# A change to a kernel

A Trainium2 kernel in Tile. Each change is traced through the code before it is run; then its result is given, and at the end why.

## The inputs

From the reference program:

~~~python
D_MODEL = 1024
BATCH = 1
SEQ = 1024
DEPTH = 1
DEC_BATCH = 8
DEC_SEQ = 4
PAST_LEN = 256
PAGE_SIZE = 128
MIX_W = D_MODEL
MLSTM_W = MIX_W // 2
MLSTM_HEADS = 4
MLSTM_DH = MLSTM_W // MLSTM_HEADS
ATTN_W = MIX_W - MLSTM_W
ATTN_HEADS = 8
ATTN_DH = ATTN_W // ATTN_HEADS
DILATED = ((128, 1), (512, 4), (2048, 16))
WINDOW_MAX = 2048
BLK = 128
CONV_W = 4
CHUNK = 64
MEM_LEN = 256
MEM_HEADS = 4
MEM_DH = D_MODEL // MEM_HEADS
D_FF = -(-8 * D_MODEL // (3 * 256)) * 256
EPS = 1e-6
_WIDTHS = (MLSTM_W, MLSTM_W, MLSTM_W, MLSTM_W, MLSTM_HEADS, MLSTM_HEADS, ATTN_W, ATTN_W, ATTN_W)
SPLIT_POINTS = tuple(int(s) for s in np.cumsum(_WIDTHS)[:-1])
N_IN = int(sum(_WIDTHS))
kernel_name = 'hymba_mlstm_dilated_swa_memxattn_step'
_drawn_inputs = setup_inputs
def setup_inputs(seed: int = 0) -> dict:
    key = jax.random.key(seed)
    ks = jax.random.split(key, 32)
    nrm = lambda i, shape, s=1.0: jax.random.normal(ks[i], shape, jnp.float32) * s
    wb = min(WINDOW_MAX, PAST_LEN)
    b_gates = jnp.concatenate([nrm(20, (MLSTM_HEADS,), 0.1),
                               jnp.linspace(3.0, 6.0, MLSTM_HEADS) + nrm(21, (MLSTM_HEADS,), 0.1)])
    return {
        'x_prompt': nrm(0, (BATCH, SEQ, D_MODEL)),
        'x_sample': nrm(1, (DEC_BATCH, DEC_SEQ, D_MODEL)),
        'mem_prompt': nrm(2, (BATCH, MEM_LEN, D_MODEL)),
        'cache_attn_k': nrm(3, (DEC_BATCH, wb, ATTN_HEADS, ATTN_DH)),
        'cache_attn_v': nrm(4, (DEC_BATCH, wb, ATTN_HEADS, ATTN_DH)),
        'cache_mem_k': nrm(5, (DEC_BATCH, MEM_LEN, MEM_HEADS, MEM_DH)),
        'cache_mem_v': nrm(6, (DEC_BATCH, MEM_LEN, MEM_HEADS, MEM_DH)),
        'state_conv': nrm(7, (DEC_BATCH, CONV_W - 1, 2 * MLSTM_W)),
        'state_C': nrm(8, (DEC_BATCH, MLSTM_HEADS, MLSTM_DH, MLSTM_DH), 0.1),
        'state_n': nrm(9, (DEC_BATCH, MLSTM_HEADS, MLSTM_DH), 0.1),
        'state_m': nrm(10, (DEC_BATCH, MLSTM_HEADS)),
        'g_mix': 1.0 + nrm(11, (D_MODEL,), 0.01),
        'w_in': nrm(12, (D_MODEL, N_IN), D_MODEL ** -0.5),
        'conv_w': nrm(13, (CONV_W, 2 * MLSTM_W), CONV_W ** -0.5),
        'conv_b': nrm(14, (2 * MLSTM_W,), 0.01),
        'b_gates': b_gates,
        'g_mh': 1.0 + nrm(15, (MLSTM_W,), 0.01),
        'w_out': nrm(16, (MIX_W, D_MODEL), MIX_W ** -0.5),
        'g_mem': 1.0 + nrm(17, (D_MODEL,), 0.01),
        'w_mk': nrm(18, (D_MODEL, D_MODEL), D_MODEL ** -0.5),
        'w_mv': nrm(19, (D_MODEL, D_MODEL), D_MODEL ** -0.5),
        'g_xattn': 1.0 + nrm(22, (D_MODEL,), 0.01),
        'w_mq': nrm(23, (D_MODEL, D_MODEL), D_MODEL ** -0.5),
        'w_mo': nrm(24, (D_MODEL, D_MODEL), D_MODEL ** -0.5),
        'g_ffn': 1.0 + nrm(25, (D_MODEL,), 0.01),
        'w_gate': nrm(26, (D_MODEL, D_FF), D_MODEL ** -0.5),
        'w_up': nrm(27, (D_MODEL, D_FF), D_MODEL ** -0.5),
        'w_down': nrm(28, (D_FF, D_MODEL), D_FF ** -0.5),
        'g_final': 1.0 + nrm(29, (D_MODEL,), 0.01),
    }
def setup_inputs(seed=0):
    import zlib
    import numpy as np
    out = dict(_drawn_inputs(seed))
    spreads = {}
    factors = {'g_mix': 2.694,
     'g_mh': 8.0,
     'g_mem': 5.748,
     'g_xattn': 8.0,
     'g_ffn': 31.486,
     'g_final': 34.228,
     'conv_b': 6.92}
    for name, (base, spread) in spreads.items():
        noise = np.random.default_rng([zlib.crc32(name.encode()), seed]).standard_normal(out[name].shape)
        drawn = base * np.exp(spread * noise) if base else spread * noise
        out[name] = __import__('jax').numpy.asarray(drawn.astype(out[name].dtype))
    for name, factor in factors.items():
        out[name] = (out[name] * factor).astype(out[name].dtype)
    return out
~~~

## The kernel

This version passes the check below. Parts that the changes do not touch are left out, as marked.

~~~python
import math
from contextlib import ExitStack
import concourse.bass as bass
import concourse.tile as tile
from concourse import bass_utils, mybir
from concourse.masks import make_identity
F32 = mybir.dt.float32
F32R = mybir.dt.float32r
I32 = mybir.dt.int32
AF = mybir.ActivationFunctionType
ALU = mybir.AluOpType
AX = mybir.AxisListType
P = 128
D = 1024
KT = D // P
NP = 1024
NS = 32
T = NP + NS
BL = ((0, 384), (384, 384), (768, 288))
XBL = (BL[2], BL[0], BL[1])
TT = tuple((i * P, P) for i in range(8)) + ((NP, NS),)
# ... lines 22 to 27 stand in the diff
C_CW, C_CB, C_GMH = 40, 72, 80
NCOLS = 84
class Arena:
    def __init__(self, ap, n):
        self.ap, self.free = ap, [(0, n)]
    def take(self, n, top=False):
        order = range(len(self.free))
        for i in reversed(order) if top else order:
            off, size = self.free[i]
            if size >= n:
                at = off + size - n if top else off
                rest = [(off, at - off), (at + n, off + size - at - n)]
                self.free[i:i + 1] = [r for r in rest if r[1]]
                return Buf(self, at, n)
        return None
    def give(self, off, n):
        out = []
        for o, s in sorted(self.free + [(off, n)]):
            if out and out[-1][0] + out[-1][1] == o:
                out[-1] = (out[-1][0], out[-1][1] + s)
            else:
                out.append((o, s))
        self.free = out
class Buf:
    def __init__(self, arena, off, n):
        self.arena, self.off, self.n = arena, off, n
        self.ap = arena.ap[:, off:off + n]
    def __getitem__(self, key):
        return self.ap[key]
    def view(self, **dims):
        names = list(dims)
        return self.ap.rearrange(f"p ({' '.join(names)}) -> p {' '.join(names)}", **dims)
    def drop(self):
        self.arena.give(self.off, self.n)
class Zone:
    def __init__(self, *arenas):
        self.arenas = list(arenas)
    def take(self, n, top=False):
        for a in self.arenas:
            if b := a.take(n, top):
                return b
        raise MemoryError(f"{n} of {[a.free for a in self.arenas]}")
class Parts:
    def __init__(self, zone, k, n):
        self.bufs = [(zone.take(n), zone.take(n)) for _ in range(k)]
    def hi(self, k, s=slice(None)):
        return self.bufs[k][0][:, s]
    def lo(self, k, s=slice(None)):
        return self.bufs[k][1][:, s]
    def rh(self, k, s=slice(None)):
        return R(self.hi(k, s))
    def rl(self, k, s=slice(None)):
        return R(self.lo(k, s))
    def drop(self):
        for h, l in self.bufs:
            h.drop(), l.drop()
class Ring:
    def __init__(self, items):
        self.items, self.i = list(items), 0
    def next(self):
        x = self.items[self.i % len(self.items)]
        self.i += 1
        return x
    def drop(self):
        for b in self.items:
            b.drop()
def R(ap):
    return ap.bitcast(F32R)
def body(tc, ctx, I, O):
    nc = tc.nc
    pool = ctx.enter_context(tc.tile_pool(name="sb", bufs=1))
# ... lines 99 to 105 stand in the diff
    ar = Zone(arena(pool, NFL, "f_all"))
    gz = Zone(arena(pool, NG, "g_all"))
    xpool = ExitStack()
    ar.arenas.append(arena(xpool.enter_context(tc.tile_pool(name="sbx", bufs=1)), NX + NY - 3 * P, "f_x"))
    padz = arena(xpool.enter_context(tc.tile_pool(name="sbq", bufs=1)), 3 * P, "g_p")
    mixT = dram.tile([P, 8, T], F32, name="mixT")
    x2T = dram.tile([P, 8, T], F32, name="x2T")
    x3T = dram.tile([P, 8, T], F32, name="x3T")
    rowsD = dram.tile([32, 2, P], F32, name="rowsD")
    mkD = dram.tile([P, 8, 256], F32, name="mkD")
    mvD = dram.tile([P, 2, D], F32, name="mvD")
    gbanks = Ring([0, 1, 2])
    mbanks = Ring([3, 4, 5, 6, 7])
    early = []
    def gb():
        return PS[:, early.pop(0) if early else gbanks.next(), :]
    def mb():
        return PS[:, mbanks.next(), :]
    vec, act, pe, gp, sy = nc.vector, nc.scalar, nc.tensor, nc.gpsimd, nc.sync
    ident = ar.take(P)
    make_identity(nc, ident.ap)
    one = ar.take(2)
    vec.memset(one.ap, 1.0)
    cols = ar.take(NCOLS)
    sy.dma_start(cols.ap, I["cols"])
    def col(j):
        return cols[:, j:j + 1]
    srcs = []
    for i in range(4):
        srcs += [I["w_cm"][i, 0], I["w_cm"][i, 1]]
        if i:
            srcs += [I["w_v"][i - 1, 0], I["w_v"][i - 1, 1]]
        srcs += [I["w_cm"][i, j] for j in (2, 3, 4)]
    wmem = len(srcs)
    srcs += [I["w_mk"][j] for j in range(8)]
    srcs += [I["w_mv"][j] for j in range(8)]
# ... lines 142 to 161 stand in the diff
    raws = Ring([ar.take(1056) for _ in range(2)])
    wslots = [tuple(gall[:, o:o + 1024] for o in a) for a in wat]
# ... lines 164 to 175 stand in the diff
        act.copy(R(dst_hi), raw)
        eng.tensor_tensor(R(dst_lo), raw, dst_hi, ALU.subtract)
        return raw
    class W:
        at, sent = 0, 0
    def wload(upto_reader):
        while W.sent < len(srcs) and after[W.sent] < upto_reader:
            split(*wslots[slot_of[W.sent]], srcs[W.sent].rearrange("p k c -> p (k c)"))
            W.sent += 1
    def wtile(j):
        return tuple(R(w).rearrange("p (k c) -> p k c", k=8) for w in wslots[slot_of[j]])
    def weight():
        j = W.at
        wload(j)
        W.at += 1
        return wtile(j)
    def weights(n):
        wload(W.at)
        out = [wtile(j) for j in range(W.at, W.at + n)]
        W.at += n
        assert W.at <= W.sent
        return out
    def weight_pair():
        wload(W.at)
        out = []
        for part in range(2):
            a, b = (wat[slot_of[j]][part] for j in (W.at, W.at + 1))
            lo, step = min(a, b), abs(a - b)
            out.append(R(gall[:, lo:lo + 2 * step]).rearrange("p (a x) -> p a x", a=2))
        W.at += 2
        return tuple((lambda k, v=v: v[:, :, P * k:P * k + P]) for v in out), a < b
    def mm(out, l, r, start, stop):
        pe.matmul(out, l, r, start=start, stop=stop)
    pending = []
    def later(units, fn):
        pending.append([units, fn])
    def tick():
        for p in pending:
            p[0] -= 1
        due = [p for p in pending if p[0] < 0]
        pending[:] = [p for p in pending if p[0] >= 0]
        for _, fn in due:
            fn()
    def flush():
        while pending:
            tick()
    sides = []
    def hook(n=1):
        for _ in range(n):
            while sides:
# ... lines 226 to 233 left out
    def unit(out, w, x, n0, n, K=KT):
        s = slice(n0, n0 + n)
        for k in range(K):
            mm(out, w[0][:, k], x.rh(k, s), k == 0, False)
            mm(out, w[0][:, k], x.rl(k, s), False, False)
            mm(out, w[1][:, k], x.rh(k, s), False, k == K - 1)
    def tunit(out, x, n0, n, w, by_pass=False):
        s = slice(n0, n0 + n)
        passes = [(x.rh, 0), (x.rh, 1), (x.rl, 0)]
        todo = [(k, p) for p in passes for k in range(KT)] if by_pass else [(k, p) for k in range(KT) for p in passes]
# ... lines 244 to 250 left out
        for _ in range(3):
# ... lines 252 to 262 left out
    def rstd(sqs, n, rcol, rbc):
        tiles = [(o, min(P, n - o)) for o in range(0, n, P)]
        full = n // P
        y = None
        def by_token():
            nonlocal y
            pb = PS[:, 7, 504:512]
            v = small.next()
            if n % P:
                vec.memset(v[:, :len(tiles)], 1.0)
            for j, (o, m) in enumerate(tiles):
                for a in sqs:
                    mm(pb[:m, j:j + 1], a[:, o:o + m], one[:, 0:1], a is sqs[0], a is sqs[-1])
            vec.tensor_scalar(v[:, :full], pb[:, :full], 1.0 / D, EPS, ALU.mult, ALU.add)
            if n % P:
                m = n % P
                vec.tensor_scalar(v[:m, full:full + 1], pb[:m, full:full + 1], 1.0 / D, EPS, ALU.mult, ALU.add)
            y = newton(v[:, :len(tiles)], len(tiles))
            if rcol is not None:
                vec.tensor_copy(rcol, y)
        def over_all():
            pb = PS[:, 7, :n]
            for j, (o, m) in enumerate(tiles):
                mm(pb[:, o:o + m], y[:m, j:j + 1].to_broadcast([m, P]), ident[:m, :m], True, True)
            act.copy(rbc, pb)
        return by_token, over_all
    rbc = ar.take(T)
    rcol = ar.take(9)
    phase = []
    def take(n, top=False):
        b = ar.take(n, top)
        phase.append(b)
        return b
# ... lines 296 to 300 left out
    XCH, XT = ((0, 128), (128, 256), (384, 384), (768, 288)), (range(0, 1), range(1, 3), range(3, 6), range(6, 9))
    azs, mzs = Arena(az.ap, az.n), Arena(mz.ap, mz.n)
    xr = [(mzs if c else azs).take(8 * n) for c, (_, n) in enumerate(XCH)]
# ... lines 304 to 313 left out
        n0, n = XCH[c]
        sy.dma_start(xr[c].view(k=8, n=n), I["xT"][:, :, n0:n0 + n])
    xload(0)
    act.activation(one[:, 1:2], one[:, 0:1], AF.Exp)
    for j in range(2):
        raw = raws.next()[:, :1056]
        sy.dma_start(raw, I["w_v0"][:, 1056 * j:1056 * j + 1056])
        hi, lo = (qkz[:, 2112 * a + 1056 * j:2112 * a + 1056 * j + 1056] for a in range(2))
# ... lines 322 to 326 left out
        n0, n = XCH[c]
        parts_in(xr[c].view(k=8, n=n), C_GMIX, n0, n, h1)
# ... lines 329 to 334 left out
        n0, n = XCH[c]
# ... lines 336 to 386 left out
    def gates():
# ... lines 388 to 390 left out
        pb = mb()
# ... lines 392 to 402 left out
        act.activation(e, e, AF.Exp, scale=-1.0)
# ... lines 404 to 421 left out
        t2 = ga.take(8)
# ... lines 423 to 439 left out
        vec.tensor_tensor_scan(mu, u_, u_, mp, op0=ALU.max, op1=ALU.max)
# ... lines 441 to 491 left out
    def attention(i):
# ... lines 493 to 502 left out
        def scores(j):
# ... lines 504 to 507 left out
            last = None
            for o, w in ((0, 384), (384, 256)) if cn == 640 else [(o, min(512, cn - o)) for o in range(0, cn, 512)]:
# ... lines 510 to 516 left out
                last = m
# ... lines 518 to 553 left out
    def conv(j, n0, n, ps, dst):
# ... lines 555 to 573 left out
        th = tmp.next()[:, :n]
        act.activation(th, y, AF.Tanh, scale=0.5)
# ... lines 576 to 631 left out
        pb = mb()
# ... lines 633 to 643 left out
        vec.scalar_tensor_tensor(qwm.view(b=8, x=33)[:, :, 0:32:8], qp[:, sS].rearrange("p (t b) -> p b t", t=4), 0.5,
                                 bcS[:, h, 32:64].rearrange("p (t b) -> p b t", t=4), ALU.mult, ALU.mult)
# ... lines 646 to 681 left out
        for _ in range(5 if h == 3 else 3):
# ... lines 683 to 740 left out
        for t, (n0, n) in enumerate(TT):
# ... lines 742 to 758 left out
        for n0, n in BL:
# ... lines 760 to 834 left out
        M.raw, M.rc, M.rb = z.take(8 * 256), z.take(2), z.take(256)
# ... lines 836 to 841 left out
    def mix_tile(mix, k, n0, n, eng=gp):
# ... lines 843 to 847 left out
    def memory(mixload):
        by_token, over_all = rstd([M.raw[:, :256]], 256, M.rc.ap, M.rb.ap)
# ... lines 850 to 866 left out
        for j in range(4):
            w, inorder = weight_pair()
            s = M.stg.next().view(t=2, a=2, c=P)
            for t in range(2):
                pb = gb()
                src = pb[:, :256].rearrange("p (a c) -> p a c", a=2)
# ... lines 873 to 879 left out
        for _ in mixload:
            pass
    for i in range(4):
        if not i:
            steps = {}
# ... lines 885 to 911 left out
    slot = gz.take(2 * T)
    assert slot.off == wat[WSLOTS][0]
    mix = M.mix = Parts(gz, 7, T)
    def mixload():
        for j, k in enumerate((4, 0, 5, 1, 6, 2)):
            for n0, n in XBL:
                mix_tile(mix, k, n0, n, gp if j < 3 else vec)
                yield
    memory(mixload())
    slot.drop()
    mix.bufs += Parts(gz, 1, T).bufs
    for n0, n in XBL:
        mix_tile(mix, 7, n0, n, vec)
    qkz.drop()
    qpad[1].items[1].drop()
    for b in phase:
        b.drop()
    phase.clear()
    ar.arenas.pop()
    xpool.close()
    gz.arenas.append(arena(ctx.enter_context(tc.tile_pool(name="sbg", bufs=1)), NX, "g_x"))
    xpool = ExitStack()
    gz.arenas.append(arena(xpool.enter_context(tc.tile_pool(name="sby", bufs=1)), NY, "g_y"))
    tmp = Ring([ar.take(512) for _ in range(4)])
    stage = Ring([ar.take(384) for _ in range(4)])
    sqa = ar.take(T)
    def residual(xin, src, spill, xout, g, blocks):
        for k in range(8):
            w = weight()
            for n0, n in blocks:
                pb = gb()
                t = stage.next()[:, :n]
                sy.dma_start(t, src[:, k, n0:n0 + n])
                unit(pb[:, :n], w, xin, n0, n)
                x = tmp.next()[:, :n]
                vec.tensor_tensor(x, pb[:, :n], t, ALU.add)
                gp.dma_start(spill[:, k, n0:n0 + n], x)
                o = slice(n0, n0 + n)
                act.activation(xout.rh(k, o), x, AF.Copy, scale=col(g + k))
                vec.scalar_tensor_tensor(xout.rl(k, o), x, col(g + k), xout.hi(k, o), ALU.mult, ALU.subtract)
                s = sqa[:, n0:n0 + n]
                if k == 0:
                    act.activation(s, x, AF.Square)
                else:
                    act.activation(t, x, AF.Square)
                    gp.tensor_tensor(s, s, t, ALU.add)
        for j, (n0, n) in enumerate(blocks):
            by_token, over_all = rstd([sqa[:, n0:n0 + n]], n, None, rbc[:, n0:n0 + n])
            later(j, by_token), later(j + 1, over_all)
        tick()
    x2 = Parts(gz, 8, T)
    residual(mix, I["xT"], x2T, x2, C_GX, XBL)
    mix.drop()
    stage.drop(), tmp.drop()
# ... lines 966 to 972 stand in the diff
        o = slice(1024 * (j % 2), 1024 * (j % 2) + 1024)
        raw = split(hi[:, o], lo[:, o], src.rearrange("p a b -> p (a b)")[:, o])
        gp.dma_start(out.rearrange("p a b -> p (a b)")[:, o], raw)
    kx = tuple(R(b.view(k=8, m=256)) for b in (kxh, kxl))
    vx = tuple(R(b.view(j=2, c=D)) for b in (vxh, vxl))
    qxm = take(8 * 264).view(k=8, x=264)
# ... lines 979 to 984 stand in the diff
    oo = x2
    pxs = {}
    def xscores(hp, t):
        ps = mb()
        n = slice(P * t, P * t + P)
        for h in range(2):
            o = ps[:, 256 * h:256 * h + 256]
            for e in range(2):
                k = 4 * hp + 2 * h + e
                mm(o, q.rh(k, n), kx[0][:, k], e == 0, False)
                mm(o, q.rh(k, n), kx[1][:, k], False, False)
                mm(o, q.rl(k, n), kx[0][:, k], False, e == 1)
        m, nb, den, rr = (smx.next().ap for _ in range(4))
        vec.tensor_reduce(m, ps.rearrange("p (h m) -> p h m", h=2), AX.X, ALU.max)
        vec.tensor_scalar(nb, m, -1.0 / 16, None, ALU.mult)
        px = pxs[t] = px3.next()
        for h in range(2):
            s = slice(256 * h, 256 * h + 256)
            act.activation(px[:, s], ps[:, s], AF.Exp, bias=nb[:, h:h + 1], scale=1.0 / 16,
                           accum_out=den[:, h:h + 1])
        vec.reciprocal(rr, den)
        for h in range(2):
            s = slice(256 * h, 256 * h + 256)
            vec.tensor_scalar(px[:, s], px[:, s], rr[:, h:h + 1], None, ALU.mult)
    def xturn(t):
        n = slice(P * t, P * t + P)
        px, pb = pxs[t], mb()
# ... lines 1012 to 1014 left out
        for h in range(2):
            act.copy(R(pth[h][:, :, n]), pbv[:, h])
            vec.tensor_tensor(R(ptl[h][:, :, n]), pbv[:, h], pth[h][:, :, n], ALU.subtract)
    def xvalues(hp, n0, np_):
        for h in range(2):
            for e in range(2):
                po = mb()[:, :np_]
                k = 4 * hp + 2 * h + e
                for j in range(2):
                    v = slice(P * k, P * k + P)
                    mm(po, vx[0][:, j, v], R(pth[h][:, j, :np_]), j == 0, False)
                    mm(po, vx[0][:, j, v], R(ptl[h][:, j, :np_]), False, False)
                    mm(po, vx[1][:, j, v], R(pth[h][:, j, :np_]), False, j == 1)
                n = slice(n0, n0 + np_)
                act.copy(oo.rh(k, n), po)
                vec.tensor_tensor(oo.rl(k, n), po, oo.hi(k, n), ALU.subtract)
    def xsample():
        pieces = [("K", b, e) for b in range(8) for e in range(2)] + [("V", b, j) for b in range(8) for j in range(2)]
        tiles = []
        def load(n):
            while len(tiles) < min(n, len(pieces)):
                kind, b, j = pieces[len(tiles)]
# ... lines 1037 to 1043 left out
        for i, (kind, b, e) in enumerate(pieces):
# ... lines 1045 to 1072 left out
        pb = mb()
# ... lines 1074 to 1081 left out
    def wq(k, n0, n):
        m = min(n0 + n, NP) - n0
        w = weight()
        pb = gb()
        unit(pb[:, :n], w, x2, n0, n)
        tick()
        t = tmp.next()[:, :n]
        vec.tensor_tensor(t, pb[:, :n], rbc[:, n0:n0 + n], ALU.mult)
        s = slice(0, m)
        act.copy(q.rh(k, s), t[:, :m])
        vec.tensor_tensor(q.rl(k, s), t[:, :m], q.hi(k, s), ALU.subtract)
# ... lines 1093 to 1106 left out
    for u in range(31):
# ... lines 1108 to 1111 left out
        for g, at in groups:
            if at <= u:
                next(g, None)
        if u == 7:
            xs = xsample()
            next(xs)
        if u == 8:
            sides.append(xs)
        hook(2 if u < 20 else 1)
    drain()
    mbanks = Ring([3, 4, 5, 6, 7])
    for b in (q, kxh, kxl, vxh, vxl, *pXT):
        b.drop()
    for b in phase:
        b.drop()
    phase.clear()
    px3.drop(), tmp.drop()
    tmp, stage = Ring([ar.take(512) for _ in range(4)]), Ring([ar.take(384) for _ in range(4)])
    x3 = Parts(gz, 8, T)
    residual(oo, x2T, x3T, x3, C_GF, BL)
    oo.drop()
    tmp.drop(), stage.drop()
    gz.arenas.pop()
# ... lines 1135 to 1217 stand in the diff
    import numpy as np
    m = _mult(d)
    return np.where(m > 0, 8.0 * np.log(np.maximum(m, 1)), NEG).astype(np.float32)
def layouts(x):
    import numpy as np
    f = {k: np.asarray(v) for k, v in x.items()}
    c = np.ascontiguousarray
    def chan(a):
        return c(a.T.reshape(8, P, -1).transpose(1, 0, 2))
    def wt(w):
        return c(w.reshape(8, P, -1, P).transpose(2, 1, 0, 3))
    def pc(v):
        return v.reshape(-1, P).T
    a = {}
    xs = f["x_sample"].transpose(1, 0, 2).reshape(NS, D)
    a["xT"] = chan(np.concatenate([f["x_prompt"][0], xs], 0))
    a["memT"] = chan(f["mem_prompt"][0])
    w = f["w_in"]
    qm, km, vm, om, gates = w[:, 0:512], w[:, 512:1024], w[:, 1024:1536], w[:, 1536:2048], w[:, 2048:2056]
    qa, ka, va = w[:, 2056:2568], w[:, 2568:3080], w[:, 3080:3592]
    a["w_cm"] = c(np.stack([wt(m) for m in (qa, ka, qm, km, om)], 1))
    a["w_v"] = c(np.stack([wt(m)[1:] for m in (vm, va)], 1))
# ... lines 1240 to 1246 stand in the diff
    a["bg"] = c(np.tile(f["b_gates"].reshape(2, 4).T, (8, 1)))
    a["sconv"] = c(f["state_conv"].reshape(8, 3, 8, P).transpose(3, 2, 1, 0).reshape(P, 192))
    C = np.concatenate([f["state_C"], f["state_n"][..., None]], -1)
    a["state_C"] = c(C.transpose(2, 1, 0, 3))
    a["state_m"] = c(f["state_m"].T)
    a["cacheK"] = c(f["cache_attn_k"].reshape(8, 256, 4, P).transpose(0, 3, 2, 1))
    a["cacheV"] = c(f["cache_attn_v"].reshape(8, 2, P, 512).transpose(0, 2, 1, 3))
    a["memK"] = c(f["cache_mem_k"].reshape(8, 256, 4, 2, P).transpose(0, 3, 4, 2, 1))
    a["memV"] = c(f["cache_mem_v"].reshape(8, 2, P, D))
    a["c_lm"] = _logm(np.arange(P)[:, None] + 896 - np.arange(1024)[None])
    a["c_cm"] = np.where(np.arange(P)[:, None] <= np.arange(P)[None], 0.0, NEG).astype(np.float32)
    tb_t, tb_b = np.arange(NS) // 8, np.arange(NS) % 8
    ok = (tb_b[:, None] == tb_b[None]) & (tb_t[:, None] <= tb_t[None])
    a["c_cs"] = np.where(ok, 0.0, NEG).astype(np.float32)
    a["c_sel"] = (tb_b[:, None] == np.arange(8)[None]).astype(np.float32)
# ... lines 1262 to 1265 left out
    for g in range(2):
        new = _logm(t[:, None] - tb_t[None])
        ls[:, g, 256:] = np.where(tb_b[None] == (4 * g + b)[:, None], new, NEG)
    a["c_ls"] = ls
    return a
OUTS = dict(yT=(P, 8, T), kT=(P, 4, T), v=(T, 512), conv=(P, 216), pC=(4, P, 129), pm=(1, 4), mkT=(P, 8, 256),
            mv=(P, 2, D), sC=(P, 4, 8, 129), sm=(4, 8))
def unpack(o):
    import numpy as np
    c = np.ascontiguousarray
    def tok(a):
        return a.transpose(2, 1, 0).reshape(a.shape[2], -1)
    def samp(a):
        return c(a.reshape(4, 8, *a.shape[1:]).swapaxes(0, 1))
    y, k, v = tok(o["yT"]), tok(o["kT"]), o["v"]
    cv = o["conv"].reshape(P, 8, 27)
    sC = o["sC"].transpose(2, 1, 0, 3)
    return (c(y[:NP])[None], samp(y[NP:]),
            c(k[:NP]).reshape(1, NP, 8, 64), c(v[:NP]).reshape(1, NP, 8, 64),
            c(cv[:, :, :3].transpose(2, 1, 0)).reshape(1, 3, D),
            c(o["pC"][:, :, :128])[None], c(o["pC"][:, :, 128])[None], c(o["pm"]),
            c(tok(o["mkT"])).reshape(1, 256, 4, 256), c(o["mv"].transpose(1, 0, 2)).reshape(1, 256, 4, 256),
            samp(k[NP:]).reshape(8, 4, 8, 64), samp(v[NP:]).reshape(8, 4, 8, 64),
            c(cv[:, :, 3:].reshape(P, 8, 3, 8).transpose(3, 2, 1, 0)).reshape(8, 3, D),
            c(sC[..., :128]), c(sC[..., 128]), c(o["sm"].T))
def build(nc, arrays):
    I = {n: nc.dram_tensor(f"in_{n}_dram", a.shape, mybir.dt.from_np(a.dtype), kind="ExternalInput").ap()
         for n, a in arrays.items()}
    O = {n: nc.dram_tensor(f"out_{n}_dram", s, F32, kind="ExternalOutput").ap() for n, s in OUTS.items()}
    with tile.TileContext(nc) as tc, ExitStack() as ctx:
        ctx.enter_context(tc.manual_schedule(engines={mybir.EngineType.SP}))
        body(tc, ctx, I, O)
# ... lines 1298 to 1305 left out
~~~

## The check

Each version is built for the chip and then run in the instruction-level simulator with its race detector on. The run must end, and the outputs must be finite and agree with the reference within bounds. A version can fail by a data race, a semaphore race, a deadlock, NaN or inf, wrong values, a read of memory that it has not written, or a refusal by the build. The simulator fills memory that was never written with NaN and refuses most reads of bytes that still belong to an earlier tile. Tile gives a tile its slot at its first write; tiles of one tag take their slots in the order in which the code first writes them, while other ready work may be reordered; a deadlock over slots is found when the kernel is built. The race detector takes semaphore waits and drains, with what follows from them, as order. Queue order serves between TensorE's matmuls and transposes, except in the row-tile case below; on another engine it does not order a compute instruction's write after an earlier compute instruction's read, whatever the distance. It also counts as data races, when nothing orders them, two engines on one PSUM bank and 32-partition quadrant, reads included; two matmuls from different row tiles of one tiling mode into one bank and quadrant; and two Pool instructions in which different Q7 cores both read or both write the same 16 partitions, the cores being counted from each operand's start partition. A wait on an engine's compute instruction covers its earlier compute instructions. Most reads of SBUF or PSUM bytes last written under another tensor's name are refused, padding included.

## Change 1, to the kernel above

~~~diff
--- before.py
+++ after.py
@@ -22,6 +22,8 @@
 NF = 22
 EPS = 1e-6
 NEG = -1e30
+HT, QT = T // 2, T // 4
+NPAIR, NGRP = 9, 3
 CK = 0.5 * 128.0 ** -0.5
 WSLOTS = 3
 C_GMIX, C_GX, C_GF, C_GFIN, C_GMEM = 0, 8, 16, 24, 32
@@ -99,7 +101,7 @@
     psum = ctx.enter_context(tc.tile_pool(name="ps", bufs=1, space=bass.MemoryType.PSUM))
     dram = ctx.enter_context(tc.tile_pool(name="dr", bufs=1, space=bass.MemoryType.DRAM))
     PS = psum.tile([P, 8, 512], F32, name="banks")
-    NA, NG, NX, NY = 53152, 28320, 9504, 3072
+    NA, NG, NX, NY = 53152, 28320, 5808, 6768
     NFL = NA - NG - NX - NY
     def arena(pool, n, name):
         return Arena(pool.tile([P, n], F32, name=name), n)
@@ -142,20 +144,8 @@
     srcs += [I["w_out"][j] for j in range(8)]
     srcs += [I["w_mq"][j] for _ in BL for j in range(8)]
     srcs += [I["w_mo"][j] for j in range(8)]
-    FBL = ((0, 400), (400, 400), (800, 256))
-    GROUPS = [[0]] + [list(range(g, g + 3)) for g in range(1, NF, 3)]
-    def ffn_order():
-        out = []
-        for g in range(len(GROUPS) + 1):
-            if g < len(GROUPS):
-                out.append(("gu", g))
-            if g:
-                out.append(("d", g - 1))
-        return out
     wffn = len(srcs)
-    for what, g in ffn_order():
-        for f in GROUPS[g]:
-            srcs += [I["w_gate"][f], I["w_up"][f]] if what == "gu" else [I["w_down"][f]]
+    srcs += [I["w_gate"][0], I["w_up"][0]]
     gz.take(2 * WSLOTS * 1024)
     gall = gz.arenas[0].ap
     wat = [(1024 * j, 1024 * (j + WSLOTS)) for j in range(WSLOTS)] + [(2 * WSLOTS * 1024, (2 * WSLOTS + 1) * 1024)]
@@ -164,12 +154,12 @@
     slot_of = []
     after = []
     for j in range(len(srcs)):
-        four = wmem + WSLOTS <= j < wmem + 16 or j >= wffn + WSLOTS
+        four = wmem + WSLOTS <= j < wmem + 16
         seen = {t: i for i, t in enumerate(slot_of)}
         slot = min(range(WSLOTS + four), key=lambda t: seen.get(t, -1) if t < WSLOTS or seen.get(t, -1) >= j - 8 else -1)
         new = slot == WSLOTS and seen.get(slot, -1) < j - 8
         slot_of.append(slot)
-        after.append((wmem if j < wffn else wffn) - 1 if new else seen.get(slot, -1))
+        after.append(wmem - 1 if new else seen.get(slot, -1))
     def split(dst_hi, dst_lo, src, eng=vec, n=1024):
         raw = raws.next()[:, :n]
         sy.dma_start(raw, src)
@@ -966,7 +956,6 @@
     px3 = Ring([ar.take(512) for _ in range(3)])
     mc = Ring([take(1024), take(1024), sqa])
     tmp = Ring([ar.take(384) for _ in range(3)])
-    q = Parts(gz, 8, 384)
     kxh, kxl, vxh, vxl = (gz.take(2048) for _ in range(4))
     def xkv(j):
         hi, lo, src, out = ((kxh, kxl, mkD, O["mkT"]), (vxh, vxl, mvD, O["mv"]))[j // 2]
@@ -979,6 +968,7 @@
     gp.memset(qxm, 0.0)
     pXT = [gz.take(2 * 384) for _ in range(4)]
     pth, ptl = ([b.view(j=2, n=384) for b in pXT[2 * a:2 * a + 2]] for a in range(2))
+    q = Parts(gz, 8, 384)
     smx = Ring([take(2) for _ in range(8)])
     xsx = take(260)
     mbanks.items.remove(7)
@@ -1135,83 +1125,355 @@
     xpool.close()
     ar.arenas.append(arena(ctx.enter_context(tc.tile_pool(name="sbz", bufs=1)), NY, "f_y"))
     sqa.drop()
-    xs = ar.take(8 * T).view(k=8, t=T)
-    def xsload():
-        for k in range(0, 8, 2):
-            sy.dma_start(xs[:, k:k + 2], x3T[:, k:k + 2])
-    later(4, xsload)
-    t5 = Ring([ar.take(400) for _ in range(6)])
-    ab = Ring([Parts(gz, 3, T) for _ in range(2)])
-    wslots[WSLOTS] = tuple(gz.take(1024).ap for _ in range(2))
-    abufs = {}
-    s3, t4 = Ring(t5.items[:3]), Ring(t5.items[3:])
-    mbanks.i = 0
-    for what, g in ffn_order():
-        fs = GROUPS[g]
-        if what == "gu":
-            a = abufs[g] = ab.next()
-            for j, f in enumerate(fs):
-                wg_, wu = weights(2)
-                for n0, n in BL:
-                    pg, pu = gb(), mb()
-                    unit(pg[:, :n], wg_, x3, n0, n)
-                    tick()
-                    unit(pu[:, :n], wu, x3, n0, n)
-                    tick()
-                    z, th, bu = (t5.next()[:, :n] for _ in range(3))
-                    vec.tensor_tensor(z, pg[:, :n], rbc[:, n0:n0 + n], ALU.mult)
-                    act.activation(th, z, AF.Tanh, scale=0.5)
-                    vec.scalar_tensor_tensor(z, th, 1.0, z, ALU.add, ALU.mult)
-                    vec.tensor_tensor(bu, pu[:, :n], rbc[:, n0:n0 + n], ALU.mult)
-                    gp.tensor_tensor(z, z, bu, ALU.mult)
-                    o = slice(n0, n0 + n)
-                    act.copy(a.rh(j, o), z)
-                    vec.tensor_tensor(a.rl(j, o), z, a.hi(j, o), ALU.subtract)
+    B11, T2, T1, T3, B21, B22, T4 = range(7)
+    SEVEN = (B11, T2, T1, T3, B21, B22, T4)
+    wraw = [low.ap for low in (Buf(ar.arenas[0], raws.items[0].off, 2112), ar.take(2112))]
+    stmp = ar.take(1024)
+    th = ar.take(T)
+    U = ar.take(4 * T)
+    assert U.off + T >= sqa.off + T and wraw[1].shape[1] + 3535 <= sqa.off
+    Gb = ar.take(2 * T)
+    ur = ar.take(4 * HT)
+    cs = ar.take(2 * T)
+    def part(b, i, n):
+        return b[:, n * i:n * i + n]
+    wfree = [j for j in range(WSLOTS) if j not in slot_of[-2:]][0]
+    more = {0: 1, 1: 2, 2: 0}[wfree]
+    blocks = [1024 * wfree, 1024 * (wfree + 3)]
+    blocks += [1024 * j for j in range(6) if j not in (wfree, wfree + 3, more, more + 1)]
+    gx = gz.arenas[1].ap
+    wholes = [(gall, 23040 + T * i) for i in range(5)] + [(gx, T * i) for i in range(5)]
+    late = [(gall, 1024 * more, 0), (gall, 1024 * more, 1), (gall, 1024 * more + T, 0)]
+    free = {(id(a), o, h): (a, o, h) for a, o in wholes for h in range(2)}
+    def piece(x):
+        a, o, h = x
+        return a[:, o + HT * h:o + HT * h + HT]
+    def give(x):
+        free[id(x[0]), x[1], x[2]] = x
+    def take_half():
+        k = min(free, key=lambda k: ((k[0], k[1], 1 - k[2]) in free, k[0] != id(gall), k[1]))
+        return free.pop(k)
+    def take_whole():
+        k = next(k for k in free if k[2] == 0 and (k[0], k[1], 1) in free)
+        x = free.pop(k)
+        del free[k[0], k[1], 1]
+        return x
+    give((gx, 5 * T, 0))
+    class Op:
+        def __init__(self, n):
+            self.k = [None] * n
+        def put(self, k, src, eng=vec):
+            self.k[k] = (take_half(), take_half())
+            hi, lo = (piece(x) for x in self.k[k])
+            act.copy(R(hi), src)
+            eng.tensor_tensor(R(lo), src, hi, ALU.subtract)
+        def ap(self, k):
+            return tuple(piece(x) for x in self.k[k])
+        def drop(self):
+            for pair in self.k:
+                for x in pair:
+                    give(x)
+    def x3op(k0, h):
+        o = Op(4)
+        for k in range(4):
+            o.k[k] = tuple((b.arena.ap, b.off, h) for b in x3.bufs[k0 + k])
+        return o
+    ops = {B11: x3op(0, 0), B21: x3op(4, 0), B22: x3op(4, 1), T1: Op(4), T2: Op(4), T3: Op(4), T4: Op(4)}
+    b12 = x3op(0, 1)
+    xr = [part(U, 1, 2 * T).rearrange("p (a n) -> p a n", a=2), cs.ap.rearrange("p (a n) -> p a n", a=2)]
+    tt2 = [part(U, 1, T).rearrange("p (a n) -> p a n", a=2), part(ur, 1, T).rearrange("p (a n) -> p a n", a=2)]
+    def xrload(k):
+        sy.dma_start(xr[k % 2], x3T[:, k::4])
+    def xsums(k):
+        x, (t1, t2) = xr[k % 2], (tt2[k % 2][:, a] for a in range(2))
+        for a in range(2):
+            act.activation(x[:, a], x[:, a], AF.Copy, scale=col(C_GF + k + 4 * a))
+        vec.tensor_tensor(t1, x[:, 0, HT:], x[:, 0, :HT], ALU.subtract)
+        gp.tensor_tensor(x[:, 0, HT:], x[:, 1, HT:], x[:, 0, HT:], ALU.subtract)
+        vec.tensor_tensor(t2, x[:, 1, HT:], t1, ALU.subtract)
+        ops[T2].put(k, t2)
+        ops[T1].put(k, t1, gp)
+        if k >= 2:
+            gp.tensor_tensor(x[:, 1, :HT], x[:, 1, :HT], t2, ALU.subtract)
         else:
-            a = abufs[g]
-            ws = weights(len(fs))
-            last = g == len(GROUPS) - 1
-            for n0, n in FBL if last else BL:
-                end = n0 + n == T
-                for d in range(8):
-                    pb = gb()
-                    for j in range(len(fs)):
-                        o = slice(n0, n0 + n)
-                        mm(pb[:, :n], ws[j][0][:, d], a.rh(j, o), j == 0, False)
-                        mm(pb[:, :n], ws[j][0][:, d], a.rl(j, o), False, False)
-                        mm(pb[:, :n], ws[j][1][:, d], a.rh(j, o), False, j == len(fs) - 1)
-                    x = xs[:, d, n0:n0 + n]
-                    vec.scalar_tensor_tensor(x, pb[:, :n], 0.5, x, ALU.mult, ALU.add)
-                    if not last:
-                        continue
-                    t = (s3 if d == 0 else t4).next()[:, :n]
-                    act.activation(t, x, AF.Square)
-                    act.activation(x, x, AF.Copy, scale=col(C_GFIN + d))
-                    if d == 0:
-                        sqs = [t]
-                    elif d == 7 and end:
-                        sqs.append(t)
+            ops[T3].put(k, x[:, 0, HT:], gp)
+        if k < 2:
+            xrload(k + 2)
+    def xsums_late():
+        for x in b12.k:
+            give(x[0]), give(x[1])
+        for x in late:
+            give(x)
+        for k in (2, 3):
+            ops[T3].put(k, xr[k % 2][:, 0, HT:], gp if k == 3 else vec)
+        for k in (2, 3):
+            ops[T4].put(k, xr[k % 2][:, 1, :HT], gp if k == 3 else vec)
+        for k in (0, 1):
+            (h1_, l1_), (h2_, l2_) = ops[B21].ap(k), ops[T2].ap(k)
+            a, b = part(ur, 2 + k, HT), part(cs, k, HT)
+            eng = gp if k else vec
+            eng.tensor_tensor(a, h1_, h2_, ALU.subtract)
+            eng.tensor_tensor(b, l1_, l2_, ALU.subtract)
+            eng.tensor_tensor(a, a, b, ALU.add)
+            ops[T4].put(k, a, eng)
+    pslots = Ring([gall[:, o:o + 1024] for o in blocks])
+    sums = [part(stmp, i, 512) for i in range(2)]
+    def wseven(a11, a12, a21, a22, n):
+        s1, s2 = (x[:, :n] for x in sums)
+        def s12():
+            gp.tensor_tensor(s1, a21, a22, ALU.add)
+            gp.tensor_tensor(s2, s1, a11, ALU.subtract)
+            return s2
+        def s3():
+            gp.tensor_tensor(a21, a11, a21, ALU.subtract)
+            return a21
+        def s4():
+            gp.tensor_tensor(s2, a12, s2, ALU.subtract)
+            return s2
+        def ready(src):
+            src = src()
+            b = pslots.next()
+            hi, lo = b[:, :n], b[:, 512:512 + n]
+            act.copy(R(hi), src)
+            vec.tensor_tensor(R(lo), src, hi, ALU.subtract)
+            return tuple(R(x).rearrange("p (k c) -> p k c", c=P) for x in (hi, lo))
+        return [lambda s=s: ready(s) for s in (lambda: a11, s12, lambda: s1, s3, lambda: a12, s4, lambda: a22)]
+    def aload(f):
+        w = wraw[f % 2]
+        sy.dma_start(w[:, 0:1024], I["w_gate"][f].rearrange("p k c -> p (k c)"))
+        sy.dma_start(w[:, 1024:2048], I["w_up"][f].rearrange("p k c -> p (k c)"))
+    def aseven(f):
+        w = wraw[f % 2]
+        return wseven(*(w[:, o:o + 512] for o in (0, 512, 1024, 1536)), 512)
+    def bload(i):
+        sy.dma_start(wraw[i % 2][:, 0:1536], I["w_down4"][i // 4, i % 4].rearrange("p a b k c -> p (a b k c)"))
+    def bseven(i):
+        w = wraw[i % 2]
+        return wseven(*(w[:, 384 * j:384 * j + 384] for j in (0, 2, 1, 3)), 384)
+    X, Y, Z5, Z7 = 0, 2, 4, 6
+    def pair(b):
+        return PS[:, b:b + 2, 0:QT]
+    def two(ap):
+        return ap.rearrange("p (a n) -> p a n", a=2)
+    def product(b, w, op, more):
+        K = len(op.k)
+        for a in range(2):
+            n = slice(QT * a, QT * a + QT)
+            o = PS[:, b + a, 0:QT]
+            for k in range(K):
+                hi, lo = op.ap(k)
+                for i, (x, y) in enumerate(((w[0], hi), (w[0], lo), (w[1], hi))):
+                    pe.matmul(o, x[:, k], R(y[:, n]), start=k == 0 and i == 0 and not more,
+                              stop=k == K - 1 and i == 2, skip_group_check=more)
+    BANK = (X, Y, Z5, Z7, X, Z5, Z7)
+    aD = dram.tile([NPAIR, 7, P, HT], F32, name="aD")
+    aR = dram.tile([NF - 2 * NPAIR, P, T], F32, name="aR")
+    SPILL = {B11: 0, T3: 1, B21: 2, B22: 3, T1: 4, T2: 5, T4: 6}
+    r0, r1 = rbc[:, :HT], rbc[:, HT:T]
+    def spill(f):
+        u = part(U, f % 4, T)
+        if f >= 2 * NPAIR:
+            gp.dma_start(aR[f - 2 * NPAIR], u)
+        elif f % 2:
+            e = part(U, (f - 1) % 4, T)
+            c1, c2, c3 = (part(cs, i, HT) for i in range(3))
+            gp.tensor_tensor(c1, e[:, HT:], e[:, :HT], ALU.subtract)
+            vec.tensor_tensor(c2, u[:, HT:], c1, ALU.subtract)
+            gp.tensor_tensor(e[:, HT:], u[:, HT:], e[:, HT:], ALU.subtract)
+            vec.tensor_tensor(c3, u[:, :HT], c2, ALU.subtract)
+            for i, ap in ((0, two(e)), (2, two(u)), (4, cs[:, :3 * HT].rearrange("p (a n) -> p a n", a=3))):
+                gp.dma_start(aD[f // 2, i:i + ap.shape[1]].rearrange("a p n -> p a n"), ap)
+    def aevac(f, p):
+        u2, u3 = (part(ur, 2 * (1 - f % 2) + i, HT) for i in range(2))
+        g, u = part(Gb, f % 2, T), part(U, f % 4, T)
+        if p == 0:
+            act.copy(two(u2), pair(X))
+        elif p == 1:
+            vec.tensor_tensor(two(u2), two(u2), pair(Y), ALU.add)
+        elif p == 3:
+            vec.tensor_tensor(two(u3), two(u2), pair(Z7), ALU.add)
+            vec.tensor_tensor(two(u[:, HT:]), two(u3), pair(Z5), ALU.add)
+        elif p == 4:
+            vec.tensor_tensor(two(g[:, :HT]), pair(X), two(r0), ALU.mult)
+        elif p == 5:
+            vec.tensor_tensor(two(g[:, HT:]), two(u2), pair(Z5), ALU.add)
+            vec.tensor_tensor(g[:, HT:], g[:, HT:], r1, ALU.mult)
+            act.activation(th.ap, g, AF.Tanh, scale=0.5)
+            vec.scalar_tensor_tensor(g, th.ap, 1.0, g, ALU.add, ALU.mult)
+        elif p == 6:
+            vec.tensor_tensor(two(u[:, :HT]), two(u3), pair(Z7), ALU.add)
+            gp.tensor_tensor(u, u, rbc.ap, ALU.mult)
+            gp.tensor_tensor(u, g, u, ALU.mult)
+            spill(f)
+    def first():
+        z_, bu_, u = part(Gb, 0, T), part(Gb, 1, T), part(U, 0, T)
+        wg_, wu = weights(2)
+        for j, (n0, n) in enumerate(BL):
+            pg, pu = gb(), mb()
+            unit(pg[:, :n], wg_, x3, n0, n)
+            tick()
+            unit(pu[:, :n], wu, x3, n0, n)
+            tick()
+            o = slice(n0, n0 + n)
+            z, bu = z_[:, o], bu_[:, o]
+            vec.tensor_tensor(z, pg[:, :n], rbc[:, o], ALU.mult)
+            act.activation(th[:, o], z, AF.Tanh, scale=0.5)
+            vec.scalar_tensor_tensor(z, th[:, o], 1.0, z, ALU.add, ALU.mult)
+            vec.tensor_tensor(bu, pu[:, :n], rbc[:, o], ALU.mult)
+            gp.tensor_tensor(u[:, o], z, bu, ALU.mult)
+            xsums(j)
+        flush()
+        xsums(3)
+        xsums_late()
+    bops = {}
+    rawB = Ring([part(cs, i, HT) for i in range(4)])
+    xsb = [part(U, 2, T), part(Gb, 0, T), part(U, 1, T), th.ap, part(U, 3, T), part(U, 0, T), part(Gb, 1, T), part(ur, 1, T)]
+    builds = [(g, p) for g in range(NGRP) for p in range(7)]
+    def build():
+        while builds and len(free) >= 6:
+            g, p = builds.pop(0)
+            o = bops[g, p] = Op(3)
+            for k in range(3):
+                raw = rawB.next()
+                sy.dma_start(raw, aD[3 * g + k, SPILL[SEVEN[p]]])
+                o.put(k, raw)
+    def xsload(q):
+        for d in (q, q + 4):
+            sy.dma_start(xsb[d], x3T[:, d])
+    def bevac(g, q, p):
+        u2 = part(ur, q % 2, HT)
+        lo, hi = xsb[q], xsb[q + 4]
+        def add(x, b):
+            vec.scalar_tensor_tensor(two(x), pair(b), 0.5, two(x), ALU.mult, ALU.add)
+        if p == 0:
+            act.activation(two(u2), pair(X), AF.Copy, scale=0.5)
+        elif p == 1:
+            add(u2, Y)
+        elif p == 2:
+            add(hi[:, HT:], Z5)
+        elif p == 3:
+            add(hi[:, HT:], Z7)
+            gp.tensor_tensor(hi[:, HT:], hi[:, HT:], u2, ALU.add)
+        elif p == 4:
+            add(lo[:, :HT], X)
+        elif p == 5:
+            add(lo[:, HT:], Z5)
+            gp.tensor_tensor(lo[:, HT:], lo[:, HT:], u2, ALU.add)
+        elif p == 6:
+            add(hi[:, :HT], Z7)
+            gp.tensor_tensor(hi[:, :HT], hi[:, :HT], u2, ALU.add)
+    NL = NF - 2 * NPAIR
+    wl, al = {}, {}
+    def last_weights(j):
+        raw = part(cs, j % 2, 1024)
+        sy.dma_start(raw, I["w_down"][j].rearrange("p k c -> p (k c)"))
+        (a, o, _), (b, o2, _) = take_whole(), take_whole()
+        hi, lo = a[:, o:o + 1024], b[:, o2:o2 + 1024]
+        act.copy(R(hi), raw)
+        vec.tensor_tensor(R(lo), raw, hi, ALU.subtract)
+        wl[j] = tuple(R(x).rearrange("p (k c) -> p k c", c=P) for x in (hi, lo))
+    def last_hidden(j):
+        o = al[j] = Op(2)
+        for h in range(2):
+            raw = rawB.next()
+            sy.dma_start(raw, aR[j, :, HT * h:HT * h + HT])
+            o.put(h, raw)
+    def last_ready(s):
+        todo = [lambda j=j: last_weights(j) for j in range(NL)] + [lambda j=j: last_hidden(j) for j in range(NL)]
+        need = [2, 2, 2, 2, 4, 4, 4, 4]
+        while len(wl) + len(al) < 8:
+            n = len(wl) + len(al)
+            room = sum((k[0], k[1], 1) in free for k in free if k[2] == 0) if n < 4 else len(free)
+            if room < need[n] or (n < 4 and s < 2 * n):
+                break
+            todo[n]()
+    steps = [("a", f, p) for f in range(1, NF) for p in range(7)]
+    steps += [("b", i, p) for i in range(4 * NGRP) for p in range(7)]
+    seven, ready = {}, {}
+    def ensure(n):
+        while len(ready) < min(n, len(steps)):
+            kind, i, p = steps[len(ready)]
+            if p == 0:
+                if kind == "a":
+                    seven[kind, i] = aseven(i)
+                    if i + 1 < NF:
+                        aload(i + 1)
                     else:
-                        gp.tensor_tensor(sqs[0], sqs[0], t, ALU.add)
-                    tick()
-                if last:
-                    r = rbc[:, n0:n0 + n]
-                    by_token, over_all = rstd(sqs, n, None, r)
-                    def out(d, n0=n0, n=n, r=r, eng=vec):
-                        x = xs[:, d:d + 2, n0:n0 + n]
-                        for j in range(2):
-                            eng.tensor_tensor(x[:, j], x[:, j], r, ALU.mult)
-                        sy.dma_start(O["yT"][:, d:d + 2, n0:n0 + n], x)
-                    if end:
-                        by_token()
-                        flush()
-                        over_all()
-                        for d in (0, 4, 2, 6):
-                            out(d, eng=gp if d == 2 else vec)
-                    else:
-                        later(1, by_token), later(2, over_all)
-                        for d, at in ((2, 2), (0, 3), (4, 5), (6, 7)):
-                            later(at, lambda d=d, f=out: f(d, eng=gp if d == 2 else vec))
+                        bload(0)
+                else:
+                    seven[kind, i] = bseven(i)
+                    if i + 1 < 4 * NGRP:
+                        bload(i + 1)
+            ready[kind, i, p] = seven[kind, i][p]()
+    xrload(0), xrload(1)
+    aload(1)
+    first()
+    for s, (kind, i, p) in enumerate(steps):
+        ensure(s + 4)
+        w = ready[kind, i, p]
+        if kind == "a":
+            o = ops[SEVEN[p]]
+            product(BANK[p], w, o, p in (4, 5))
+            aevac(i, p)
+            if i == NF - 1:
+                o.drop()
+                build()
+                if p == 6:
+                    xsload(0)
+            continue
+        g, q = i // 4, i % 4
+        o = bops[g, p]
+        product(BANK[p], w, o, p > 3)
+        bevac(g, q, p)
+        if q == 3:
+            o.drop()
+        if not builds and g == NGRP - 1:
+            last_ready(7 * q + p)
+        else:
+            build()
+        if g == 0 and p == 2 and q < 3:
+            xsload(q + 1)
+    s3, t4 = Ring([stmp[:, 272 * i:272 * i + 272] for i in range(3)]), Ring([ur[:, 272 * i:272 * i + 272] for i in range(3)])
+    gbanks = Ring([0, 1, 2])
+    for n0, n in ((0, 264), (264, 264), (528, 272), (800, 256)):
+        end = n0 + n == T
+        h, o = n0 // HT, slice(n0 % HT, n0 % HT + n)
+        for d in range(8):
+            pb = gb()
+            for j in range(NL):
+                hi, lo = al[j].ap(h)
+                mm(pb[:, :n], wl[j][0][:, d], R(hi[:, o]), j == 0, False)
+                mm(pb[:, :n], wl[j][0][:, d], R(lo[:, o]), False, False)
+                mm(pb[:, :n], wl[j][1][:, d], R(hi[:, o]), False, j == NL - 1)
+            x = xsb[d][:, n0:n0 + n]
+            vec.scalar_tensor_tensor(x, pb[:, :n], 0.5, x, ALU.mult, ALU.add)
+            t = (s3 if d == 0 else t4).next()[:, :n]
+            act.activation(t, x, AF.Square)
+            act.activation(x, x, AF.Copy, scale=col(C_GFIN + d))
+            if d == 0:
+                sqs = [t]
+            elif d == 7 and end:
+                sqs.append(t)
+            else:
+                gp.tensor_tensor(sqs[0], sqs[0], t, ALU.add)
+            tick()
+        r = rbc[:, n0:n0 + n]
+        by_token, over_all = rstd(sqs, n, None, r)
+        def out(d, n0=n0, n=n, r=r, eng=vec):
+            for j in range(2):
+                x = xsb[d + j][:, n0:n0 + n]
+                eng.tensor_tensor(x, x, r, ALU.mult)
+                sy.dma_start(O["yT"][:, d + j, n0:n0 + n], x)
+        if end:
+            by_token()
+            flush()
+            over_all()
+            for d in (0, 4, 2, 6):
+                out(d, eng=gp if d == 2 else vec)
+        else:
+            later(1, by_token), later(2, over_all)
+            for d, at in ((2, 2), (0, 3), (4, 5), (6, 7)):
+                later(at, lambda d=d, f=out: f(d, eng=gp if d == 2 else vec))
 def _mult(d):
     return (d >= 0) * ((d <= 128) * 1 + ((d % 4 == 0) & (d <= 512)) * 1 + ((d % 16 == 0) & (d <= 2048)) * 1)
 def _logm(d):
@@ -1240,7 +1502,9 @@
     a["w_v0"] = c(np.concatenate([vm[:, :P], va[:, :P], gates], 1).reshape(8, P, 264).transpose(1, 0, 2)).reshape(P, -1)
     for n in ("w_out", "w_mk", "w_mv", "w_mq", "w_mo", "w_gate", "w_up"):
         a[n] = wt(f[n])
-    a["w_down"] = c(f["w_down"].reshape(NF, P, 8, P))
+    wd = f["w_down"].reshape(NF, P, 8, P)
+    a["w_down"] = c(wd[2 * NPAIR:])
+    a["w_down4"] = c(wd[:2 * NPAIR].reshape(NGRP, NPAIR // NGRP, 2, P, 2, 4, P).transpose(0, 5, 3, 2, 4, 1, 6))
     a["cols"] = c(np.concatenate([pc(f["g_mix"]), pc(f["g_xattn"]), pc(f["g_ffn"]), pc(f["g_final"]), pc(f["g_mem"]),
                                   f["conv_w"].reshape(4, 8, P).transpose(2, 1, 0).reshape(P, 32),
                                   pc(f["conv_b"]), pc(f["g_mh"])], 1))
~~~

### Trace

1. The hunks in order.
 - Constants: HT=528, QT=264, NPAIR=9, NGRP=3.
 - Pools: NX/NY go from 9504/3072 to 5808/6768.
 - Weight list: the FFN entries shrink to gate 0 and up 0. The fourth weight slot is no longer used after `wmem + 16`.
 - Cross-attention: `q` is taken after `pXT`.
 - FFN: replaced by seven-product block multiplies on PSUM pairs 0-1, 2-3, 4-5 and 6-7, with DRAM tiles `aD` and `aR` and a hand-kept list of half pieces.
 - Layout: `w_down` keeps its last four tiles, and `w_down4` holds the first 18.

2. Does the space still close? 5808+6768 = 12576 = 9504+3072, so NFL (12256) and `f_x` are unchanged. `mix` fills gall 6144..23040, since `slot.off` is asserted and 16 x 1056 = 16896. The 5280 left in gall hold 5 pieces, `g_x` 5 with 528 over, and `g_y` 6 with 432 over: 16, which is exactly x2.

3. Why was `q` moved? With mix dropped, 16896 is free in gall. The four k/v buffers take 8192 and pXT 3072, leaving 5632: fourteen pieces of 384. The fifteenth fits the 528 in `g_x` and the sixteenth the 432 in `g_y`. Both are dropped before `gz.arenas.pop()`, so nothing is stranded. x3 then takes 6144..23040 again, and `wholes` starts at 23040 and at `gx` offset 0, in the bytes `oo` freed. No overlap.

4. FFN buffers in `ar`: wraw[1] 2112, stmp 1024, th 1056, U 4224, then Gb, ur and cs at 2112 each. Visible persistent takes sum to 3391; the constant 3535 in the assert suggests 144 more, from lines left out. On that figure 12256-3535 = 8721 holds the first four (8416), and `f_y` 6768 holds 6336. The exact total cannot be formed from the printed lines, but the assert fits this layout: sqa.off = 3535+2048+1536 = 7119, U.off = 7727, and 2112+3535 = 5647 <= 7119.

5. `sqa` is dropped while rstd closures that read it are pending. Does anything write those bytes before a closure is emitted? The tick in `residual` fires by_token 0; the first two ticks in `first()` fire by_token 1 and 2. Before them only `xrload` (U from 2T up, at 9839, and cs) and `aload(1)` (wraw[1], ending at 5647) write, and sqa is 7119..8175. The first write to `th` follows tick two. The assert line closes this. Is rbc ready? over_all 0 fires at tick one, 1 at tick two, 2 at tick three; block 0 reads after tick two, so yes.

6. Weight slots. For wfree=0, `more`=1: blocks are 0, 3, 4, 5, and `late` covers 1024..2608 inside 1024..3072. For wfree=1: blocks 1, 4, 0, 5, late 2048..3632. For wfree=2: blocks 2, 5, 3, 4, late 0..1584. All disjoint. `ensure(s + 4)` makes steps s..s+3 ready on four slots; step s+3 reuses the slot of s-1, whose product is already emitted. `weights(2)` meets its assert because both slots' earlier readers are below wffn.

7. Half-piece counts. Initially 21. T1 and T2 take 8 each and T3 for k=0,1 takes 4: 20, leaving one. `xsums_late` gives 8 from B12 and 3 late, then T3 takes 4 and T4 8: one left. The last a-trip drops 7 x 8, so 57 in all, giving nine builds of 6. Group 0's q=3 adds seven, group 1's five: 21 in all. Each `bops[g, p]` exists before its use; group 1 p=2 is built at group 0's first drop.

8. Does `last_ready` finish? It needs 16 halves as eight wholes for weights, then 16 more for hidden values. At s=27 every group-2 op has been dropped, so the rest of the 57 is free and whole pieces abound. `wl` and `al` each reach four entries.

9. Algebra. Weights run a11, S2, S1, S3, a12, S4, a22, against B11, T2, T1, T3, B21, B22, T4. `s12` gives a21+a22-a11, `s3` overwrites a21 after S1 was formed, `s4` gives a12-S2. In `xsums`, t1=B12-B11, T3=B22-B12, t2=B22-t1, and T4 is B21-T2, negated. Evacuation: X=P1+P2 is C11; u2=P1+P6; g's second half is u2+P5+P3; u's second is u2+P7+P5; u's first is u2+P7+a22(B21-T2). All right, including the sign.

10. PSUM accumulation. `more` is (4,5) in phase a, so Z7 restarts at p=6 after u3 took P7. In phase b it is p>3, and Z7 keeps P7, which `add(hi[:, :HT], Z7)` needs. In between no other start=True matmul touches banks 0-7: `flush()` emptied the pending list. The Trainium skill's PSUM page says a matmul without first_mm adds where the bit is set; P1, P5 and P7 set those columns. Each VectorE instruction has one PSUM input, and Pool has none.

11. Storage in `spill`: `aD` indices are e=(B11,T3) at 0,1, u=(B21,B22) at 2,3, cs=(T1,T2,T4) at 4..6, matching SPILL. Is e[HT:] replaced too early? c1 reads it earlier in the code, and Tile orders that. Pair f=0 lies in U part 0, written by `first()`. `w_down4` transposes to g,q,p,r,ch,k,c; `bseven` picks (0,2,1,3), so a12 is r=1, ch=0. Rows are then d=q and q+4, columns even and odd f: consistent with xsb[q] and xsb[q+4].

12. Aliases of xsb. d=0 and 4 are U2 and U3, whose last hidden values f=18 and 19 were sent out by then. d=7 is ur[T:2T], while bevac's u2 uses ur[0:T] and t4 uses ur[:816]. `late` temporaries `part(cs, k, HT)` come after T3 of k=3 was put. `rawB` and `last_weights` share cs in program order.

13. Tail: blocks at 0, 264, 528, 800 give (h, offset) of (0,0), (0,264), (1,0), (1,272), each within 528. rstd with n=264 has two full tiles and one of 8, and the memset covers the rest. gbanks 0..2 avoid bank 7.

14. SP keeps program order, and every dependence points backwards, so no cycle is seen. Rounding grows through the extra sums, but operands stay split hi/lo in three passes, so a small factor over the former error is expected. The riskiest access is the early DMA into U and wraw[1] beside the pending sqa reads, closed by the `assert U.off + T >= sqa.off + T` line. What remains open is the unseen persistent total and the numeric bound. The forecast is a pass.

Verdict before the run: it passes the check (chance of passing: 83 in 100).

### Result

The version passed the check. It also gave the right result on a Trainium2 chip.

## Why change 1 passed

A near version produced NaN or inf:

~~~text
NonfiniteError: f_all_66 has 67 nan elements, 52.34375%
~~~

From that version to this one:

~~~diff
--- before.py
+++ after.py
@@ -1129,7 +1129,8 @@
     SEVEN = (B11, T2, T1, T3, B21, B22, T4)
     wraw = [low.ap for low in (Buf(ar.arenas[0], raws.items[0].off, 2112), ar.take(2112))]
+    stmp = ar.take(1024)
+    th = ar.take(T)
     U = ar.take(4 * T)
-    th = ar.take(T)
-    stmp = ar.take(1024)
+    assert U.off + T >= sqa.off + T and wraw[1].shape[1] + 3535 <= sqa.off
     Gb = ar.take(2 * T)
     ur = ar.take(4 * HT)
@@ -1262,7 +1263,7 @@
             for k in range(K):
                 hi, lo = op.ap(k)
-                mm(o, w[0][:, k], R(hi[:, n]), k == 0 and not more, False)
-                mm(o, w[0][:, k], R(lo[:, n]), False, False)
-                mm(o, w[1][:, k], R(hi[:, n]), False, k == K - 1)
+                for i, (x, y) in enumerate(((w[0], hi), (w[0], lo), (w[1], hi))):
+                    pe.matmul(o, x[:, k], R(y[:, n]), start=k == 0 and i == 0 and not more,
+                              stop=k == K - 1 and i == 2, skip_group_check=more)
     BANK = (X, Y, Z5, Z7, X, Z5, Z7)
     aD = dram.tile([NPAIR, 7, P, HT], F32, name="aD")
@@ -1365,5 +1366,5 @@
     wl, al = {}, {}
     def last_weights(j):
-        raw = wraw[j % 2][:, 0:1024]
+        raw = part(cs, j % 2, 1024)
         sy.dma_start(raw, I["w_down"][j].rearrange("p k c -> p (k c)"))
         (a, o, _), (b, o2, _) = take_whole(), take_whole()
~~~

The riskiest spot is `sqa.drop()` while two `rstd` closures that read `sqa` are still pending. Tile honours the order of the code between conflicting accesses, so a write placed before them simply replaces their input. With `stmp` and `th` taken ahead of `U`, offsets run stmp 5647, th 6671, U 7727; `xrload(0)` writes from U+2T = 9839, clear of `sqa` at 7119 to 8175. The new `assert U.off + T >= sqa.off + T` pins this layout. `th` and the first part of `U` do overlap `sqa`, but their first writes follow the second tick, by which time every `by_token` has been issued.

In the near version `U` came first, at 5647, so `xrload(0)` wrote 7759 to 9871 and replaced `sqa` columns 640 to 1055 with raw signed `x3T` before `by_token` 1 and 2 read them. The message's 67 elements are 52.34375% of 128, which fits one token tile, likely 640 to 767: about half the sums over partitions turn negative, and `newton` (left out) likely returns NaN for them. The rule, that the bytes of an arena piece may be overwritten only after their deferred readers are issued, comes from the code.

The trace in hindsight. The forecast was right, and step 5 decided it, with step 14 naming the same access and assert. Step 7 is false: "one left" after `xsums_late` should be none, since 1 + 8 + 3 = 12 halves go to 4 for T3 and 8 for T4; and "57 in all" should be 56, seven ops of 8. Step 8 repeats it in "the rest of the 57". Nine builds of 6 still fit in 56, so nothing follows from the error. Step 4 took the 144 unseen columns from the assert's 3535, a guess from left-out lines; the run confirms the layout fits. The open doubt about rounding is also settled by the pass, and the chip's right result agrees.

To carry over. When a change reuses arena space whose readers are deferred closures, compute the offsets and check that every write issued before those closures, early prefetch DMAs included, misses the bytes they still read.
